# A change to a kernel

A Trainium2 kernel in raw Bass. Each change is traced through the code before it is run; then its result is given, and at the end why.

## The inputs

From the reference program:

~~~python
D_MODEL = 1024
BATCH = 1
SEQ = 512
DEPTH = 2
DEC_BATCH = 8
DEC_SEQ = 8
PAST_LEN = 256
PAGE_SIZE = 128
HEAD_DIM = 64
N_MOBA_HEADS = 4
N_SWA_HEADS = 4
SWA_GROUPS = ((128, 1), (512, 4), (2048, 16))
N_SWA_GROUPS = len(SWA_GROUPS)
N_ATTN_HEADS = N_MOBA_HEADS + N_SWA_GROUPS * N_SWA_HEADS
ATTN_IN = 3 * N_ATTN_HEADS * HEAD_DIM
ATTN_OUT = (N_MOBA_HEADS + N_SWA_HEADS) * HEAD_DIM
MOBA_BLOCK = 256
MOBA_TOPK = 3
Q_BLOCK = 128
ROPE_THETA = 10000.0
GLA_HEADS = 4
GLA_DK = D_MODEL // 2 // GLA_HEADS
GLA_DV = D_MODEL // GLA_HEADS
GLA_RANK = 16
GLA_TAU = 16.0
GLA_CHUNK = 64
GLA_IN = 2 * GLA_HEADS * GLA_DK + 2 * GLA_HEADS * GLA_DV
D_FF = 2816
CONV_W = 3
N_EVEN = (DEPTH + 1) // 2
N_ODD = DEPTH // 2
DN_ALPHA = (2.0 * DEPTH) ** 0.25
DN_BETA = (8.0 * DEPTH) ** -0.25
LN_EPS = 1e-5
RMS_EPS = 1e-6
kernel_name = "moba_dilated_gla_convffn_deepnorm_step"
~~~

The reference program's inputs, by name, type and shape:

~~~text
x_prompt: float32 [1, 512, 1024]
x_sample: float32 [8, 8, 1024]
cache_moba_kv: float32 [1, 20, 128, 2, 4, 64]
state_swa0_kv: float32 [1, 8, 128, 2, 4, 64]
state_swa1_kv: float32 [1, 8, 256, 2, 4, 64]
state_swa2_kv: float32 [1, 8, 256, 2, 4, 64]
state_gla: float32 [1, 8, 4, 128, 256]
state_ffn_conv: float32 [2, 8, 2, 5632]
page_table: int32 [8, 2]
attn_w_in: float32 [1, 1024, 3072]
attn_w_out: float32 [1, 512, 1024]
gla_w_in: float32 [1, 1024, 3072]
gla_w_a1: float32 [1, 1024, 16]
gla_w_a2: float32 [1, 16, 512]
gla_b_a: float32 [1, 512]
gla_norm_g: float32 [1, 256]
gla_w_out: float32 [1, 1024, 1024]
ln_mix_g: float32 [2, 1024]
ln_mix_b: float32 [2, 1024]
ffn_w_up: float32 [2, 1024, 5632]
ffn_conv_w: float32 [2, 3, 5632]
ffn_conv_b: float32 [2, 5632]
ffn_w_down: float32 [2, 2816, 1024]
ln_ffn_g: float32 [2, 1024]
ln_ffn_b: float32 [2, 1024]
~~~

## The kernel

This version passes the check below. Parts that the changes do not touch are left out, as marked.

~~~python
from contextlib import ExitStack
import concourse.bass as bass
from concourse import mybir
F32 = mybir.dt.float32
F32R = mybir.dt.float32r
I32 = mybir.dt.int32
U8 = mybir.dt.uint8
ALU = mybir.AluOpType
ACT = mybir.ActivationFunctionType
AXX = mybir.AxisListType.X
P = 128
D = 1024
KD = D // P
NP = 512
SEQS, T_NEW = 8, 8
NS = SEQS * T_NEW
NT = NP + NS
# ... lines 18 to 20 left out
HALF = 512
SPLIT = NT // 2
PRE = NP - SPLIT
HD = 64
PAGE = 128
DFF = 2816
# ... lines 27 to 32 stand in the diff
LN_EPS = 1e-5
RMS_EPS = 1e-6
ATT_SCALE = HD ** -0.5
GH, GK, GV = 4, 128, 256
NLEV = 7
TAU = 16.0
# ... lines 39 to 41 left out
GROUP_BLOCKS = [n_ // P for n_ in GROUP_KEPT]
# ... lines 43 to 48 left out
KEY_BLOCKS = [(GROUP_AT[g_] + GROUP_KEPT[g_], NS, g_, None) for g_ in range(4)]
# ... lines 50 to 54 left out
UNITS = ([("attn_in", c, NTILE) for c in range(12)] + [("attn_out", c, NTILE) for c in range(2)]
         + [("up0", j, 4) for j in range(NJ)] + [("down0", c, NTILE) for c in range(2 * len(DOWN_GROUPS))]
         + [("gla_qk", c, 4) for c in range(4)] + [("gla_a1", 0, 2)] + [("gla_vr", c, NTILE) for c in range(8)]
         + [("gla_out", c, NTILE) for c in range(4)]
         + [("up1", j, 4) for j in range(NJ)] + [("down1", c, NTILE) for c in range(2 * len(DOWN_GROUPS))])
UNIT_NO = {(k, c): n for n, (k, c, _) in enumerate(UNITS)}
STEPS_BEFORE = [sum(s for _, _, s in UNITS[:n]) for n in range(len(UNITS) + 1)]
# ... lines 62 to 73 left out
def norm_steps(stage):
    m = len(NORM_UNITS[stage])
    return [(c, t) for c in range(m - 2) for t in range(NTILE)] + [(m - 2 + a, t) for a, t in PAIR]
def norm_sums(stage):
    per_half = len(NORM_UNITS[stage]) // 2
    return [(c // per_half, t) for c, t in norm_steps(stage) if c % per_half == per_half - 1]
def unit_width(n):
    kind, c, _ = UNITS[n]
# ... lines 82 to 109 left out
        self.sem, self.n = sem, 0
# ... lines 111 to 113 left out
def build_program(nc, io):
    with ExitStack() as ctx:
        def sb(name, shape, dt=F32):
            return ctx.enter_context(nc.sbuf_tensor(name, shape, dt))
        def sem(name):
            return ctx.enter_context(nc.semaphore(name))
# ... lines 120 to 122 left out
        SLOT = NT + NS
# ... lines 124 to 129 left out
        ident = at_place("ident", [P, P], 27648)
# ... lines 131 to 140 left out
        ps = ctx.enter_context(nc.psum_tensor("ps", [P, 8, HALF], F32))
        TURN = (5, 6)
# ... lines 143 to 190 left out
        pair_pT = [cut(region, 0, 14 * P).rearrange("p (b c) -> p b c", b=14) for region in (attn_side, attn_side2)]
# ... lines 192 to 199 left out
        side = cut(arena, 12672, 2 * DFF)
        feat = cut(arena, 18304, 2 * NJ * SIDE).rearrange("p (v j r) -> p v j r", v=2, j=NJ)
# ... lines 202 to 262 left out
        turned = sem("turned")
        turned_out = sem("turned_out")
# ... lines 265 to 275 left out
        probs = sem("probs")
        spread_ready = sem("spread_ready")
        inverse_ready = sem("inverse_ready")
        valued = sem("valued")
# ... lines 280 to 292 left out
        soT_ready = sem("soT_ready")
        x_again = [sem(f"x_again{t}") for t in range(NTILE)]
        gb_loaded = sem("gb_loaded")
        z_read = sem("z_read")
        ln_var = sem("ln_var")
# ... lines 298 to 303 stand in the diff
        silu_done = sem("silu_done")
        tail_ready = sem("tail_ready")
        tail_turned = sem("tail_turned")
        tail_out = sem("tail_out")
        tail_stored = sem("tail_stored")
# ... lines 309 to 340 left out
        sq_done = sem("sq_done")
        go_read = sem("go_read")
        gs_read = sem("gs_read")
        y_ready = sem("y_ready")
        y_stored = sem("y_stored")
# ... lines 346 to 352 stand in the diff
            return p < CLASSES
        def prob_blocks(p):
            kind, at, _ = PASSES[p]
            if kind == "class":
                return [(0, at, 2), (P, at, 3)]
            k0 = max(0, at - 1)
            return [(kt * P, kt, 0) for kt in range(at + 1)] + [(HALF + (kt - k0) * P, kt, 1) for kt in range(k0, at + 1)]
        P_BATCH = [-(-len(prob_blocks(p)) // 4) for p in range(len(PASSES))]
        def probs_before(p):
            return 2 * p if is_class(p) else 2 * CLASSES + 4 * (p - CLASSES)
        def events(p):
            return [p] if is_class(p) else [CLASSES + 2 * (p - CLASSES) + g for g in range(2)]
        SCORES_READ = 2 * (CLASSES + 2 * PAIRS)
        PROBS_DONE = probs_before(len(PASSES))
        TO_ROWS, TO_COLS = {4: 0, 7: 1}, {5: 0, 8: 1}
        UP0 = TURNS_X + TURNS_QK
        SP_BATCH = -(-len(KEY_BLOCKS) // 4)
        batches = []
        for p in range(len(PASSES)):
# ... lines 372 to 378 stand in the diff
                batches += [("rows", TO_ROWS[p])]
            if p in TO_COLS:
                batches += [("cols", TO_COLS[p])]
# ... lines 382 to 398 stand in the diff
            return ps[:, n // 4 % 2 * 2 + bank, part * GV:part * GV + GV]
        def sample_of(i):
            return (i - PQ) // 2 + 4 * ((i - PQ) % 2)
        def head_out_place(n, rows):
            return ps[0:rows, (5, 6, 7, 4)[n % 4], 0:GV]
# ... lines 404 to 407 left out
        def unit_source(n):
            kind, c, _ = UNITS[n]
# ... lines 410 to 412 left out
            elif kind == "attn_out":
                w, k0, kn, c0, cn = io["attn_w_out"][0], 0, 4, c * HALF, HALF
            elif kind in ("down0", "down1"):
                w = io["ffn_w_down"][int(kind[-1])]
                (k0, kn), c0, cn = DOWN_GROUPS[c % len(DOWN_GROUPS)], c // len(DOWN_GROUPS) * HALF, HALF
            elif kind == "gla_qk":
# ... lines 419 to 427 left out
        def _(sp):
# ... lines 429 to 437 left out
            sp.dma_start(ident[:, :], io["ident"]).then_inc(ident_loaded, 16)
            for t in range(NTILE):
# ... lines 440 to 442 left out
                elif t == 2:
# ... lines 444 to 484 left out
                sp.dma_start(s_mask[tile][:, at + P:SCORE_COLS], given[:, at + 2 * P:S_COLS]).then_inc(smask_loaded, 16)
            sp.wait_ge(steps, STEPS_BEFORE[12])
            for s in range(4):
                load_values(s)
            load_keys((1, 0))
            sp.wait_ge(v_stored, V_STORES)
            sp.wait_ge(valued, 11)
            load_values(4)
            sp.wait_ge(valued, 14)
            load_values(5)
            sp.wait_ge(turned, KEYS_TURNED[0, 0])
            load_keys((1, 1))
            load_keys((1, 3))
            load_values(6)
            load_values(7)
            sp.wait_ge(turned, KEYS_TURNED[0, 2])
            load_keys((1, 2))
# ... lines 502 to 505 left out
            for step, tiles in (((1, 1), (0,)), ((1, 2), (2, 3)), ((1, 3), (1,))):
                sp.wait_ge(turned, KEYS_TURNED[step])
                for t in tiles:
                    load_x(t, x_again)
            def load_ln(n, which, l):
                for a, v in enumerate((io[f"ln_{which}_g"], io[f"ln_{which}_b"])):
                    sp.dma_start(gb_of[n][:, a, :], v[l:l + 1, :].partition_broadcast(P)
                                 .rearrange("q o c -> q (o c)")).then_inc(gb_loaded, 16)
            def ffn_up(l):
                for a, (r0, rn, src) in enumerate((
# ... lines 516 to 518 left out
                    sp.dma_start(side[r0:r0 + rn, :], src).then_inc(side_loaded, 16)
                base = UNIT_NO[(f"up{l}", 0)]
                with sp.Fori(0, NJ // 2) as i:
# ... lines 522 to 529 left out
            def ffn_down(l, extra):
# ... lines 531 to 533 left out
                sp.wait_ge(conv_step, (l + 1) * NJ * 13)
                load_ln(2 * l + 1, "ffn", l)
                for i, n in enumerate(range(base + 2, base + 12 + extra)):
# ... lines 537 to 557 left out
            for h in range(GH):
                if h == 0:
                    sp.wait_ge(lev_prod, GH * LEV_ALL)
                elif h == 1:
# ... lines 562 to 576 left out
        def _(pe):
            batch = Count(turned)
            def turn(pieces):
                bank = TURN[batch.n % 2]
                if batch.n >= 2:
                    pe.wait_ge(turned_out, batch.n - 1)
                if batch.n - 2 in LO_BATCHES:
                    pe.wait_ge(x_lo, LO_BATCHES.index(batch.n - 2) + 1)
                for col, src in pieces:
                    rows, cols = src.shape
                    last = pe.transpose(ps[0:cols, bank, col:col + rows], src, ident[0:rows, 0:rows])
                last.then_inc(turned, batch.one())
# ... lines 589 to 596 left out
            def three_products(out, lhs, rhs, ks, first, last):
                for i in range(ks):
                    for a, b in ((0, 0), (0, 1), (1, 0)):
                        mm = pe.matmul(out, lhs(i, a), rhs(i, b), start=first and i == 0 and a + b == 0,
                                       stop=last and i == ks - 1 and a == 1)
                return mm
            def project(n, t, k0, kn, first, last):
                parts = xTh, xTl
                w = of_unit(w_hi, n, kn), of_unit(w_lo, n, kn)
                if t == PQ:
                    for i in range(kn):
                        for b in range(2):
                            mm = pe.matmul(ps[:, t, :], xTh[:, k0 + i, NP:SLOT], w[b][:, i, :],
                                           start=first and i + b == 0, stop=last and i == kn - 1 and b == 1)
                    mm.then_inc(steps, 1)
# ... lines 612 to 624 left out
            def turn_rope(r):
# ... lines 626 to 628 left out
                turn([(j * P, roped_buf[0:n, r % 3, j * P:(j + 1) * P]) for j in range(4)])
            for n in range(12):
                c, late = divmod(n, 2)
                unit_here(n)
                for t in range(NTILE):
                    if n == 0:
                        pe.wait_ge(turned_out, 2 * t + 2)
                        lo_here(0, 2 * t + 2)
                    elif not late and c <= 4:
                        pe.wait_ge(qk_read, (c - 1) * NTILE + t + 1)
                    elif not late:
# ... lines 640 to 646 left out
            def pair_buffer(p):
                return pair_scores[(p + 1) % 2]
            def scores_of(p, e):
                kind, at, pair = PASSES[p]
                if e == 0:
                    pe.wait_ge(turned_out, UP0)
# ... lines 653 to 657 left out
                if kind == "class":
                    for g in (2, 3):
                        for b in range(2):
                            rows, c = slice(HD * b, HD * b + HD), 2 * g + pair
                            mm = pe.matmul(ps[:, 2 * (e % 2) + b, (g - 2) * P:(g - 1) * P], qkT[rows, c, q0:q1],
                                           qkT[rows, 8 + c, q0:q1], start=True, stop=True)
                else:
                    g = e % 2
                    k0 = max(0, at - 1) * P if g else 0
                    for b in range(2):
                        rows, c = slice(HD * b, HD * b + HD), 2 * g + pair
                        mm = pe.matmul(ps[:, 2 * (e % 2) + b, 0:q1 - k0], qkT[rows, c, q0:q1],
                                       qkT[rows, 8 + c, k0:q1], start=True, stop=True)
# ... lines 671 to 677 stand in the diff
                _, _, pair = PASSES[p]
                blocks = prob_blocks(p)
                bank = (4, 7)[p % 2]
                if p >= 2 and is_class(p - 2):
                    pe.wait_ge(o_classed, p - 1)
                elif p >= 2:
                    pe.wait_ge(o_made, p - 2 - CLASSES + 1)
                seen = 0
                for merged in range(2):
                    mine = [i for i, blk in enumerate(blocks) if is_class(p) and merged == 0 or not is_class(p) and blk[2] == merged]
                    for i in mine:
# ... lines 689 to 699 stand in the diff
                pe.wait_ge(inverse_ready, q + 1)
                turn([(0, rden[:, q % 4, :])])
            def spread_scales(p):
                pe.wait_ge(turned_out, batch_of("scales", p) + 1)
                pe.wait_ge(spread_ready, 1)
                bank = TURN[batch.n % 2]
                pe.wait_ge(turned_out, batch.n - 1)
                for k in range(3):
                    mm = pe.matmul(ps[:, bank, k * P:(k + 1) * P], spread_of[:, k, :], scale_rows, start=True, stop=True)
                mm.then_inc(turned, batch.one())
            def stats_to_rows(pair):
                pe.wait_ge(probs, probs_before(PQ * (pair + 1)))
                turn([(r * P, class_stat[:, PQ * pair + r, :]) for r in range(PQ)])
            def stats_to_cols(pair):
                pe.wait_ge(turned_out, batch_of("rows", pair) + 1)
                turn([(4 * t, stat_rows[:, t * P:(t + 1) * P]) for t in range(PQ)])
            scores_of(0, 0)
            scores_of(1, 1)
            for p in range(len(PASSES)):
                turn_probs(p, 0)
                if p and not is_class(p - 1):
                    spread_scales(p - 1)
# ... lines 722 to 731 stand in the diff
                    stats_to_rows(TO_ROWS[p])
                if p in TO_COLS:
                    stats_to_cols(TO_COLS[p])
            spread_scales(len(PASSES) - 1)
            def turn_keys(step):
                tile, g = step
                pe.wait_ge(k_cached[step], 64 * (1 + (g == 0)))
                blocks = [(s4, pair, b) for s4 in range(4) for pair in range(2) for b in range(GROUP_BLOCKS[g])]
                for i in range(0, len(blocks), 4):
                    turn([(j * P, key_places[step][:, s4, b, pair * P:pair * P + P])
                          for j, (s4, pair, b) in enumerate(blocks[i:i + 4])])
            def sample_scores_of(step):
                tile, g = step
                pe.wait_ge(turned_out, KEYS_TURNED[step])
# ... lines 746 to 750 left out
                for pair in range(2):
                    for s4 in range(4):
                        rows = slice(32 * s4, 32 * s4 + 32)
                        pe.matmul(ps[rows, g, 0:past], qz[:, 2 * g + pair, 4 * tile + s4].rearrange("p h q -> p (h q)"),
                                  kcT[g % 2][:, s4, pair, 0:past], start=pair == 0, stop=pair == 1, tile_position=(0, 32 * s4))
                for pair in range(2):
                    mm = pe.matmul(ps[:, g, past:past + NS],
                                   qz[:, 2 * g + pair, 4 * tile:4 * tile + 4].rearrange("p s h q -> p (s h q)"),
                                   qkT[:, 8 + 2 * g + pair, NP:NT], start=pair == 0, stop=pair == 1)
                mm.then_inc(sc_done, 1)
            def turn_sample_probs(tile):
                pe.wait_ge(probs, PROBS_DONE + 2 * tile + 2)
                for b0 in range(0, len(KEY_BLOCKS), 4):
                    turn([(j * P, sample_scores[tile][:, col:col + kn]) for j, (col, kn, _, _) in enumerate(KEY_BLOCKS[b0:b0 + 4])])
            def sample_values(tile):
# ... lines 766 to 770 left out
                pe.wait_ge(turned_out, KEYS_TURNED[KEY_STEPS[-1]] + SP_BATCH * (tile + 1))
                for merged in range(2):
                    mine = [i for i, b in enumerate(KEY_BLOCKS) if (b[2] > 0) == bool(merged)]
                    cols = slice(256 * merged, 256 * merged + 256)
                    for i in mine:
                        _, kn, g, cb = KEY_BLOCKS[i]
                        if cb is None:
                            pe.matmul(ps[:, 4, cols], sample_pT(tile, i)[0:NS, :], v_tok[0:NS, PQ, g * 256:g * 256 + 256],
                                      start=i == mine[0], stop=False, skip_group_check=True)
                            continue
                        for s4 in range(4):
                            rows = slice(32 * s4, 32 * s4 + 32)
                            mm = pe.matmul(ps[rows, 4, cols], sample_pT(tile, i)[:, rows], values_of[4 * tile + s4][:, cb, :], start=False,
                                           stop=i == mine[-1], skip_group_check=True, tile_position=(0, 32 * s4))
                mm.then_inc(spv_done, 1)
            def pick_heads(tile):
                pe.wait_ge(so_scaled, 2 * tile + 2)
                rows_of = ident[:, :].rearrange("p (s h q) -> p s h q", s=4, h=4)
                for c in range(4):
                    for b in range(2):
                        mm = pe.matmul(ps[HD * b:HD * b + HD, 7, tile * P + 32 * c:tile * P + 32 * c + 32]
                                       .rearrange("p (s q) -> p s q", s=4),
                                       o_tok[:, c * P + HD * b:c * P + HD * b + HD], rows_of[:, :, 2 * (c % 2) + b, :],
                                       start=True, stop=True, tile_position=(0, HD * b))
                mm.then_inc(so_turned, 1)
            for i, step in enumerate(KEY_STEPS):
# ... lines 797 to 800 left out
                    sample_scores_of(KEY_STEPS[i - 1])
            sample_scores_of(KEY_STEPS[-1])
            turn_sample_probs(0)
            sample_values(0)
            turn_sample_probs(1)
            pick_heads(0)
# ... lines 807 to 816 stand in the diff
                    n = NORM_UNITS[stage][c]
                    half, g = divmod(c, len(groups(0)))
                    k0, kn = groups(c)[g]
                    unit_here(n)
                    if before_tile is not None:
                        before_tile(c, t)
                    if half == 1 and g == 0:
                        pe.wait_ge(z_read, 2 * stage * NTILE + sums.index((0, t)) + 1)
                    project(n, t, k0, kn, g == 0, g == len(groups(0)) - 1)
                    for before, at in enumerate(TURN_STEPS):
                        if stage < 3 and (c, t) == norm_steps(stage)[at]:
                            pe.wait_ge(ln_done, stage * NTILE + before + 1)
# ... lines 829 to 833 left out
            def after_ln(stage, tiles):
                for t in tiles:
                    pe.wait_ge(ln_done, stage * NTILE + t + 1)
                    turn_x(t)
            def run_here(m, stage, first_batch):
                if m == 0:
                    lo_here(first_batch, 6)
                elif m == 1:
# ... lines 842 to 850 stand in the diff
                parts = xTh, xTl
                def up(j, u, first):
                    slot = (base + u) % 2
                    w = [part[:, slot, :].rearrange("p (v k c) -> p v k c", v=2, k=KD) for part in (w_hi, w_lo)]
                    pe.wait_ge(lo_done, j + (base + 1))
                    for m, (v, run) in enumerate(UP_RUNS):
                        if not first:
                            pe.wait_ge(ext_ready, j * 4 + (l * NJ * 4 - 3 + m))
                        else:
                            run_here(m, 2 * l, BATCH_LN2 if l else BATCH_LN0)
                        three_products(ps[:, m, 0:SPLIT], lambda k, a: w[a][:, v, k, :],
                                       lambda k, b: parts[b][:, k, run * SPLIT:(run + 1) * SPLIT], KD, True, True).then_inc(steps, 1)
                def turn_tail(j, u, first):
                    pe.wait_ge(tail_ready, j + (l * NJ + 1))
                    if not first:
                        pe.wait_ge(tail_out, j + (l * NJ - 1))
                    for v in range(2):
                        mm = pe.transpose(ps[0:TAIL, TURN[u], v * P:v * P + P], tl[:, u, v, :], ident[:, :])
                    mm.then_inc(tail_turned, 1)
# ... lines 870 to 872 left out
                with pe.Fori(1, NJ // 2) as i:
# ... lines 874 to 877 left out
                pe.wait_ge(ext_ready, (l + 1) * NJ * 4)
                def rows_here(c, t):
                    pe.wait_ge(h_lo, h_count(l, c, t))
                    if (c, t) == (1, 0):
                        turn_tail(NJ - 1, 1, False)
                products_before_norm(2 * l + 1, lambda c: [(4 * (c % 2), kn) for _, kn in DOWN_GROUPS], rows_here)
                pe.wait_ge(tail_out, (l + 1) * NJ)
# ... lines 885 to 888 left out
            def feature_major(i, kn, lhs, rhs, done):
# ... lines 890 to 892 left out
                for k in range(kn):
                    mm = pe.matmul(ps[:, b, 0:SPLIT], lhs(k), rhs(k, SPLIT, NT), start=k == 0, stop=k == kn - 1)
                mm.then_inc(done, 1)
            parts = xTh, xTl
            for c in range(GH):
# ... lines 898 to 900 left out
                for run in range(2):
                    for a in range(2):
                        i = 2 * c + a
                        if c == 0:
                            run_here(2 * run + a, 1, BATCH_LN1)
                        elif run == 0:
# ... lines 907 to 922 left out
            def level_products(m):
# ... lines 924 to 930 left out
                for c in range(PQ):
                    mm = pe.matmul(ps[:, TURN[m % 2], c * P:(c + 1) * P], kk[:, c * P:(c + 1) * P], qq[:, c * P:(c + 1) * P],
                                   start=True, stop=True)
                mm.then_inc(lev_prod, 1)
# ... lines 935 to 940 left out
            def turn_keys_of(h, part):
# ... lines 942 to 947 left out
                if part == 0:
                    for c in range(3):
                        mm = pe.transpose(ps[:, 7, NS + c * P:NS + (c + 1) * P], g_k[:, h, c * P:(c + 1) * P], ident[:, :])
                else:
                    pe.transpose(ps[:, 7, NS:NS + P], g_k[:, h, 3 * P:NP], ident[:, :])
                    mm = pe.transpose(ps[0:NS, 7, NS + P:NS + 2 * P], g_k[:, h, NP:NT], ident[:, :])
                mm.then_inc(keys_turned, 1)
# ... lines 955 to 971 left out
            def state_product(h, i, lhs, rhs):
# ... lines 973 to 975 left out
                mm = pe.matmul(state_place(n), lhs, rhs, start=True, stop=True)
                if n % 2:
                    mm.then_inc(gs_done, 1)
            for h in range(GH):
# ... lines 980 to 987 left out
                for c in range(PQ):
# ... lines 989 to 996 left out
                    mm = pe.matmul(place, att[h][:, c * P:(c + 1) * P], g_v[:, c, h * GV:(h + 1) * GV],
                                   start=True, stop=c == 0)
                    if c >= 1:
                        pe.wait_ge(gs_read, h * HEAD_STEPS + c)
                        mm = pe.matmul(place, g_q[:, h, c * P:(c + 1) * P], g_state[(c - 1) % 2],
                                       start=False, stop=True)
                    mm.then_inc(go_done, 1)
# ... lines 1004 to 1011 left out
                for b in range(2):
                    for s in (b, 4 + b, 2 + b, 6 + b):
                        at = 32 * (s // 4) + NS * (s % 4 // 2)
                        mm = pe.matmul(place[at:at + 32], g_qz[par][:, s, :], g_sst[h][:, s, :], start=at >= NS and b == 0, stop=b == 1,
                                       skip_group_check=True, tile_position=(0, at))
                mm.then_inc(go_done, 1)
# ... lines 1018 to 1028 left out
            def y_here(c, t):
                if c == 0:
                    if t + 1 < NTILE:
                        turn_y(t + 1)
                    pe.wait_ge(turned_out, BATCH_Y + 2 * t + 2)
                    lo_here(BATCH_Y, 2 * t + 2)
# ... lines 1035 to 1037 left out
        def _(act):
            batch = Count(turned_out)
            def take(dst, src_view):
                act.wait_ge(turned, batch.n + 1)
                act.activation(dst, src_view(ps[:, TURN[batch.n % 2], :]), ACT.Copy).then_inc(turned_out, batch.one())
            def take_x(t):
                r0, n = TILES[t]
                for half in range(2):
                    take(xTh[:, half * 4:half * 4 + 4, r0:r0 + n],
                         lambda b: b.rearrange("p (j c) -> p j c", j=4)[:, :, 0:n])
            def split_hi(n):
# ... lines 1049 to 1052 left out
                act.activation(w_hi[:, n % 2, 0:a], raw[:, n % 2, 0:a], ACT.Copy).then_inc(hi_done, 1)
            take_x(0)
            split_hi(0)
            for t in range(1, 4):
                take_x(t)
            split_hi(1)
            take_x(4)
            for n in range(12):
# ... lines 1061 to 1063 left out
                for t in range(NTILE):
                    if c >= 4 and late:
                        rows = TILES[t][1]
                        act.wait_ge(steps, steps_at("attn_in", n, t))
                        act.activation(v_tok[0:rows, t, (c - 4) * HALF:(c - 3) * HALF], ps[0:rows, t, :],
                                       ACT.Copy).then_inc(low_half if t == PQ else v_read, 1)
                    r = c * NTILE + t - 2
                    if late == (t >= 2) and 0 <= r < 4 * NTILE:
                        rc, rt = divmod(r, NTILE)
                        r0, rn = TILES[rt]
                        if rc % 2 and rt < PQ:
                            take(qkT[:, 4 * rc:4 * rc + 4, 0:NP].rearrange("p c (r j) -> p c j r", r=PQ)[:, :, 32 * rt:32 * rt + 32, :],
                                 lambda b: b.rearrange("p (c j r) -> p c j r", c=4, r=PQ))
                            continue
                        take(qkT[:, 4 * rc:4 * rc + 4, r0:r0 + rn],
                             lambda b: b.rearrange("p (j c) -> p j c", j=4)[:, :, 0:rn])
            def exps(p, b):
                kind, at, pair = PASSES[p]
                buf = pair_scores[(p + 1) % 2][:, b]
                act.wait_ge(nm_ready, p + 1)
                if kind == "class":
                    act.activation(buf[:, 0:2 * P], buf[:, 0:2 * P], ACT.Exp, bias=class_nm[:, p, b:b + 1], scale=ATT_SCALE,
                                   accum_out=class_stat[:, p, 2 + b:3 + b]).then_inc(probs, 1)
                    return
                q = (p - CLASSES) % 4
                act.activation(class_exp[:, q, b:b + 1], tile_stat[:, pair, at, b:b + 1], ACT.Exp, bias=nm[:, q, 2 + b:3 + b],
                               scale=ATT_SCALE)
                width = (at + 1) * P
                act.activation(buf[:, 0:width], buf[:, 0:width], ACT.Exp, bias=nm[:, q, b:b + 1], scale=ATT_SCALE,
                               accum_out=den[:, q, b:b + 1]).then_inc(probs, 1)
                end = HALF + min(width, 2 * P)
                act.activation(buf[:, HALF:end], buf[:, HALF:end], ACT.Exp, bias=nm[:, q, 2 + b:3 + b], scale=ATT_SCALE,
# ... lines 1096 to 1101 stand in the diff
                    k = min(4, nblk - b0)
                    take(pair_pT[b][:, b0:b0 + k, :], lambda bank: bank.rearrange("p (j c) -> p j c", j=4)[:, 0:k, :])
            def take_spread(p):
                q = p - CLASSES
                if q >= 1:
                    act.wait_ge(o_made, q)
                take(o_scale, lambda bank: bank[:, 0:3 * P])
            def take_class_out(p):
                _, r, pair = PASSES[p]
                act.wait_ge(valued, p + 1)
                act.activation(o_class[:, pair, :].rearrange("p (j r) -> p r j", r=PQ)[:, r, :], ps[:, (4, 7)[p % 2], 0:P],
                               ACT.Copy).then_inc(o_classed, 1)
            def round_out(p):
                _, qi, pair = PASSES[p]
                act.wait_ge(o_made, p - CLASSES + 1)
                act.activation(xTh[:, pair:pair + 3:2, qi * P:(qi + 1) * P], o_pair.rearrange("p (m c) -> p m c", m=2),
                               ACT.Copy).then_inc(o_hi, 1)
            exps(0, 0)
            exps(0, 1)
            for p in range(len(PASSES)):
# ... lines 1122 to 1128 stand in the diff
                if is_class(p):
                    take_class_out(p)
                else:
                    if not is_class(p - 1):
                        round_out(p - 1)
                    take(scale_rows, lambda bank: bank[0:6, 0:P])
                if p in TO_ROWS:
                    take(stat_rows.rearrange("a (j r) -> a r j", r=PQ), lambda bank: bank[0:4, :].rearrange("a (r j) -> a r j", r=PQ))
                if p in TO_COLS:
                    take(tile_stat[:, TO_COLS[p], :, :], lambda bank: bank[:, 0:4 * PQ].rearrange("p (t a) -> p t a", t=PQ))
            take_spread(len(PASSES) - 1)
            round_out(len(PASSES) - 1)
            def take_keys(i):
# ... lines 1142 to 1145 left out
                if GROUP_BLOCKS[g] == 2:
                    for s4 in range(4):
                        take(kcT[g % 2][:, s4, :, :], lambda b: b.rearrange("p (a n) -> p a n", a=2))
                else:
                    for s4 in (0, 2):
                        take(kcT[g % 2][:, s4:s4 + 2, :, :], lambda b: b.rearrange("p (s a n) -> p s a n", s=2, a=2))
            def sample_exps(tile):
                act.wait_ge(nm_ready, len(PASSES) + 1 + tile)
                for merged, (a, b) in enumerate(((0, 320), (320, SCORE_COLS))):
                    act.activation(sample_scores[tile][:, a:b], sample_scores[tile][:, a:b], ACT.Exp,
                                   bias=snm[:, tile, merged:merged + 1], scale=ATT_SCALE,
                                   accum_out=sden[:, tile, merged:merged + 1]).then_inc(probs, 1)
            def take_sample_probs(tile):
                take(qkT[0:NS, 3 * tile, 0:NP], lambda b: b[0:NS, :])
                take(qkT[:, 3 * tile + 1, 0:NP], lambda b: b)
                take(qkT[:, 3 * tile + 2, 0:2 * P], lambda b: b[:, 0:2 * P])
            def round_sample_out(tile):
                act.wait_ge(so_turned, tile + 1)
                act.activation(xTh[:, 0:4, NP + 32 * tile:NP + 32 * tile + 32],
                               ps[:, 7, tile * P:tile * P + P].rearrange("p (c n) -> p c n", c=4), ACT.Copy).then_inc(so_hi, 1)
            act.wait_ge(valued, len(PASSES))
# ... lines 1167 to 1178 left out
            def ln_roots(stage):
                for t in range(NTILE):
                    n = TILES[t][1]
                    act.wait_ge(ln_var, stage * NTILE + t + 1)
                    act.activation(ln_sd[0:n, t, 0:1], ln_mv[0:n, t, 1:2], ACT.Sqrt, bias=eps_ln[0:n, 0:1]).then_inc(ln_root, 1)
                    if stage == 3:
                        continue
                    if t < 2:
                        take_x(t)
                    elif t == 2:
                        split_hi(NORM_UNITS[stage][-1] + 1)
# ... lines 1190 to 1204 stand in the diff
                    slot = (base + u + 1) % 2
                    act.wait_ge(raw_loaded[slot], (j - u) * 16 + 32 * ((base + u + 1) // 2 + 1))
                    act.wait_ge(steps, j * 4 + STEPS_BEFORE[base])
                    act.activation(w_hi[:, slot, :], raw[:, slot, :], ACT.Copy).then_inc(hi_done, 1)
                    if not first:
                        act.wait_ge(conv_step, j * 13 + (l * NJ * 13 - 13))
                        act.wait_ge(tail_ready, j + (l * NJ - 1))
                    act.activation(fj[:, u, :, :], feat[:, :, bass.ds(j, 1), :].rearrange("p v o r -> p v (o r)"), ACT.Copy)
                    for v in range(2):
                        act.activation(ext_s[:, u, v, :, 0:2], feat[:, v, bass.ds(j, 1), 0:2 * SEQS].rearrange("p o (s r) -> p s (o r)", r=2), ACT.Copy)
                    for m, (v, run) in enumerate(UP_RUNS):
                        act.wait_ge(steps, j * 4 + (STEPS_BEFORE[base] + 1 + m))
                        if run == 0:
                            act.activation(ext[:, u, v, 2:2 + SPLIT], ps[:, m, 0:SPLIT], ACT.Copy).then_inc(ext_ready, 1)
                        else:
                            act.activation(ext[:, u, v, 2 + SPLIT:2 + NP], ps[:, m, 0:PRE], ACT.Copy)
                            act.activation(ext_s[:, u, v, :, 2:10], ps[:, m, PRE:SPLIT].rearrange("p (s t) -> p s t", s=SEQS),
                                           ACT.Copy).then_inc(ext_ready, 1)
                def silu(j, u):
                    act.wait_ge(conv_step, j * 13 + (l * NJ * 13 + 6))
                    act.activation(conv_y[:, u, 1, :], conv_y[:, u, 1, :], ACT.Silu).then_inc(silu_done, 1)
                def take_tail(j, u):
                    act.wait_ge(tail_turned, j + (l * NJ + 1))
                    dst = side[0:TAIL, :].rearrange("r (v c) -> r v c", v=2)[:, :, bass.ds(j * P, P)]
                    act.activation(dst, ps[0:TAIL, TURN[u], 0:2 * P].rearrange("r (v c) -> r v c", v=2), ACT.Copy).then_inc(tail_out, 1)
# ... lines 1230 to 1234 left out
                with act.Fori(1, NJ // 2 - 1) as i:
# ... lines 1236 to 1241 left out
                copy_up(NJ - 2, 0, False)
                silu(NJ - 2, 0)
                take_tail(NJ - 3, 1)
                copy_up(NJ - 1, 1, False)
                first_unit = UNIT_NO[(f"down{l}", 0)]
                groups = len(DOWN_GROUPS)
                def h_split(c):
                    k0, kn = DOWN_GROUPS[c % groups]
                    act.wait_ge(conv_step, (l * NJ + k0 + kn) * 13)
                    if c == 0:
                        act.wait_ge(steps, STEPS_BEFORE[first_unit])
                        for r0, n in TILES:
                            act.activation(xTh[:, 0:kn, r0:r0 + n], hT[:, 0:kn, r0:r0 + n], ACT.Copy).then_inc(h_hi, 1)
                        return
                    act.wait_ge(steps, STEPS_BEFORE[max(first_unit, first_unit + c - 1)])
                    act.activation(xTh[:, 4 * (c % 2):4 * (c % 2) + kn, 0:NT], hT[:, k0:k0 + kn, :], ACT.Copy).then_inc(h_hi, 1)
                h_split(0)
                silu(NJ - 1, 1)
                take_tail(NJ - 2, 0)
                for c in range(2 * groups - 1):
                    split_hi(first_unit + c + 1)
                    h_split(c + 1)
                    if c == 0:
                        take_tail(NJ - 1, 1)
# ... lines 1266 to 1324 left out
            for i in range(8):
                c, late = divmod(i, 2)
                for t in range(NTILE):
# ... lines 1328 to 1350 left out
                    act.activation(dst, ps[0:n, t, :], ACT.Copy).then_inc(low_half if t == PQ else tok_read, 1)
# ... lines 1352 to 1359 left out
            def scale_by_root(h):
                act.wait_ge(rs_ready, h + 1)
                for t in range(NTILE):
# ... lines 1363 to 1365 left out
                    act.activation(r, r, ACT.Copy, scale=g_rs[0:n, t, h:h + 1]).then_inc(y_ready, 1)
            for h in range(GH):
# ... lines 1368 to 1373 left out
                act.activation(o_sum_of[0:NS, :], head_out_place(h * NTILE + PQ, NS), ACT.Copy).then_inc(o_low, 1)
# ... lines 1375 to 1392 left out
        def _(dve):
# ... lines 1394 to 1403 left out
            def batch_lo(b, k0, r0, n, places):
                dve.wait_ge(turned_out, b + 1)
# ... lines 1406 to 1409 left out
            def x_los(first_batch, t):
                r0, n = TILES[t]
                for half in range(2):
# ... lines 1413 to 1420 left out
                    batch_lo(LO_BATCHES[LO_BATCHES.index(first_batch) + 2 * t + half], k0, r0, n, places)
# ... lines 1422 to 1428 left out
            for r in range(4 * NTILE):
# ... lines 1430 to 1446 left out
                dve.tensor_tensor(a4, ps[0:n, t, :].rearrange("p (h d) -> p h d", h=8),
                                  cos_t[0:n, t:t + 1, :].to_broadcast([n, 8, HD]), ALU.mult)
# ... lines 1449 to 1453 left out
                if r >= 3:
                    dve.wait_ge(turned, TURNS_X + r - 2)
# ... lines 1456 to 1469 left out
            def take_scores(p, e):
                kind, at, _ = PASSES[p]
                dve.wait_ge(s_ready, e + 1)
                for b in range(2):
                    bank, buf = ps[:, 2 * (e % 2) + b, :], pair_scores[(p + 1) % 2][:, b]
                    if kind == "class":
                        dve.tensor_tensor_reduce(buf[:, 0:2 * P], bank[:, 0:2 * P], class_mask, 1.0, LOWEST, ALU.add, ALU.max,
# ... lines 1477 to 1479 left out
                    full = 256 if g else 512
                    width = min((at + 1) * P, full)
                    acc = mx[:, (p - CLASSES) % 4, 2 * g + b:2 * g + b + 1]
                    dve.tensor_tensor_reduce(buf[:, g * HALF:g * HALF + width], bank[:, 0:width],
                                             masks[:, MASK_AT[g] + full - width:MASK_AT[g] + full],
# ... lines 1485 to 1491 stand in the diff
                        dve.wait_ge(k_stored[i], stores_[i])
                take_scores(p, events(p)[0])
            def last_scores(p):
                kind, at, pair = PASSES[p]
                if kind == "class":
# ... lines 1497 to 1502 left out
                dve.wait_ge(turned_out, batch_of("cols", pair) + 1)
                dve.tensor_tensor(mx[:, q, 2:4], mx[:, q, 2:4], tile_stat[:, pair, at, 0:2], ALU.max).then_inc(vec, vs.one())
                settle()
                dve.tensor_scalar(nm[:, q, :], mx[:, q, :], -ATT_SCALE, None, ALU.mult).then_inc(nm_ready, 1)
            def invert(p):
                _, at, pair = PASSES[p]
                q = (p - CLASSES) % 4
                dve.wait_ge(probs, probs_before(p + 1))
                dve.tensor_tensor(class_den[:, q, :], tile_stat[:, pair, at, 2:4], class_exp[:, q, :], ALU.mult).then_inc(vec, vs.one())
# ... lines 1512 to 1517 left out
            def scale_out(p):
                _, qi, pair = PASSES[p]
                dve.wait_ge(turned_out, batch_of("spread", p) + 1)
# ... lines 1521 to 1524 left out
                dve.tensor_tensor(o_scale[:, 256:384], o_class[:, pair, qi * P:(qi + 1) * P], o_scale[:, 256:384],
# ... lines 1526 to 1528 left out
            def rest_of_out(p):
                _, qi, pair = PASSES[p]
                dve.wait_ge(o_hi, p - CLASSES + 1)
                dve.tensor_tensor(xTl[:, pair:pair + 3:2, qi * P:(qi + 1) * P], o_pair.rearrange("p (m c) -> p m c", m=2),
                                  xTh[:, pair:pair + 3:2, qi * P:(qi + 1) * P].bitcast(F32), ALU.subtract).then_inc(o_lo, 1)
# ... lines 1534 to 1536 left out
            dve.tensor_copy(spread_of.rearrange("a k (b d) -> a (k b) d", b=2),
                            ident[0:6, 0:6].rearrange("a (n o) -> a n o", o=1).to_broadcast([6, 6, HD])).then_inc(spread_ready, 1)
            for p in range(len(PASSES)):
                if not is_class(p):
                    invert(p)
                if p + 1 < len(PASSES):
                    last_scores(p + 1)
                if p and not is_class(p - 1):
                    scale_out(p - 1)
                if p + 2 < len(PASSES):
                    first_scores(p + 2)
                if p and not is_class(p - 1):
                    rest_of_out(p - 1)
            scale_out(len(PASSES) - 1)
            rest_of_out(len(PASSES) - 1)
            dve.wait_ge(smask_loaded, 96)
            dve.wait_ge(turned, BATCH_BEFORE_SAMPLE)
# ... lines 1554 to 1564 left out
            def scale_sample_out(tile):
                dve.wait_ge(probs, PROBS_DONE + 2 * (tile + 1))
# ... lines 1567 to 1600 left out
            def normalise(stage, t):
# ... lines 1602 to 1604 left out
                dve.wait_ge(ln_var, stage * NTILE + t + 1)
                if t == 0:
                    dve.wait_ge(gb_loaded, 32 * (stage + 1))
                x = x_tok[0:n, t, :]
                dve.scalar_tensor_tensor(x, x, ln_mv[0:n, t, 0:1], gb_of[stage][0:n, 0, :], ALU.subtract, ALU.mult).then_inc(vec, vs.one())
                dve.wait_ge(ln_root, stage * NTILE + t + 1)
                dve.reciprocal(ln_sd[0:n, t, 1:2], ln_sd[0:n, t, 0:1]).then_inc(vec, vs.one())
                settle()
                dve.scalar_tensor_tensor(x, x, ln_sd[0:n, t, 1:2], gb_of[stage][0:n, 1, :], ALU.mult, ALU.add).then_inc(ln_done, 1)
# ... lines 1614 to 1653 left out
            def conv(j, u, l, first, amid=None):
# ... lines 1655 to 1659 left out
                for v in (1, 0):
# ... lines 1661 to 1663 left out
                    dve.wait_ge(ext_ready, j * 4 + (l * NJ * 4 + (3 if v else 4)))
# ... lines 1665 to 1676 left out
                if not first:
                    dve.wait_ge(tail_turned, j + (l * NJ - 1))
# ... lines 1679 to 1683 left out
                dve.wait_ge(silu_done, j + (l * NJ + 1))
# ... lines 1685 to 1713 left out
            def blocks(x, ncol, half):
# ... lines 1715 to 1844 left out
            def bring_state(h, c):
                n = h * HEAD_STEPS + c
                dve.wait_ge(gs_done, n // 2 + 1)
                bank = state_place(n)
                if c == 0:
                    if h == 0:
                        dve.wait_ge(q_scaled, GH)
                    dve.tensor_copy(g_state[0], bank).then_inc(gs_read, 1)
# ... lines 1853 to 1903 left out
        def _(pool):
# ... lines 1905 to 1931 left out
            pool.wait_ge(turned_out, UP0)
# ... lines 1933 to 1949 left out
            def ffn(l):
# ... lines 1951 to 1953 left out
                pool.wait_ge(tail_out, (l + 1) * NJ)
                pool.dma_start(io["ffn_p"][l, 0], side[0:2, :]).then_inc(tail_stored, 16)
                pool.dma_start(io["ffn_s"][l].rearrange("s r c -> (s r) c"), side[2:TAIL, :]).then_inc(tail_stored, 16)
# ... lines 1957 to 2012 left out
def shape_constants():
# ... lines 2014 to 2032 left out
    for g in range(4):
# ... lines 2034 to 2036 left out
        seen = (back % dil == 0) & ((back <= 128 * dil) | (g == 0))
# ... lines 2038 to 2069 left out
~~~

## The check

Each version is built for the chip and then run in the instruction-level simulator with its race detector on. The run must end, and the outputs must be finite and agree with the reference within bounds. A version can fail by a data race, a semaphore race, a deadlock, NaN or inf, wrong values, a read of memory that it has not written, or a refusal by the build. The simulator fills memory that was never written with NaN and refuses most reads of bytes that still belong to an earlier tile. The race detector takes semaphore waits and drains, with what follows from them, as order. Queue order serves between TensorE's matmuls and transposes, except in the row-tile case below; on another engine it does not order a compute instruction's write after an earlier compute instruction's read, whatever the distance. It also counts as data races, when nothing orders them, two engines on one PSUM bank and 32-partition quadrant, reads included; two matmuls from different row tiles of one tiling mode into one bank and quadrant; and two Pool instructions in which different Q7 cores both read or both write the same 16 partitions, the cores being counted from each operand's start partition. A wait on an engine's compute instruction covers its earlier compute instructions. Most reads of SBUF or PSUM bytes last written under another tensor's name are refused, padding included.

## Change 1, to the kernel above

~~~diff
--- before.py
+++ after.py
@@ -27,6 +27,7 @@
 NJ = DFF // P
 DOWN_GROUPS = [(k0, min(4, NJ - k0)) for k0 in range(0, NJ, 4)]
 SIDE = 2 * SEQS + 4
+SIDE_BANKS = (7, 4)
 UP_RUNS = [(1, 0), (0, 0), (1, 1), (0, 1)]
 TAIL = 2 + 2 * SEQS
 ALPHA = (2.0 * 2) ** 0.25
@@ -298,6 +299,8 @@
         ln_root = sem("ln_root")
         ln_done = sem("ln_done")
         side_loaded = sem("side_loaded")
+        side_turned = sem("side_turned")
+        side_taken = sem("side_taken")
         pads_zero = sem("pads_zero")
         ext_ready = sem("ext_ready")
         conv_step = sem("conv_step")
@@ -346,7 +349,7 @@
         TURNS_X = 2 * NTILE
         TURNS_QK = 4 * NTILE
         PASSES = [("class", r, pair) for pair in range(2) for r in range(PQ)]
-        PASSES += [("tile", qi, pair) for qi, pair in ((3, 0), (2, 0), (3, 1), (2, 1), (1, 0), (1, 1), (0, 0), (0, 1))]
+        PASSES += [("tile", qi, pair) for qi, pair in ((2, 0), (0, 0), (3, 0), (1, 0), (3, 1), (0, 1), (2, 1), (1, 1))]
         CLASSES = 2 * PQ
         PAIRS = 2 * PQ
         def is_class(p):
@@ -372,7 +375,8 @@
             batches += [("probs", p, 0)] * P_BATCH[p]
             if p and not is_class(p - 1):
                 batches += [("spread", p - 1)]
-            batches += [("probs", p, 1)] * P_BATCH[p]
+            if not is_class(p):
+                batches += [("probs", p, 1)] * P_BATCH[p]
             if not is_class(p):
                 batches += [("scales", p)]
             if p in TO_ROWS:
@@ -382,17 +386,18 @@
         batches += [("spread", len(PASSES) - 1)]
         def batch_of(*which):
             return UP0 + batches.index(which)
+        def probs_turned(p):
+            return batch_of("probs", p, 0 if is_class(p) else 1) + P_BATCH[p]
         BATCH_BEFORE_SAMPLE = UP0 + len(batches)
         KEYS_TURNED = {step: BATCH_BEFORE_SAMPLE + sum(2 * GROUP_BLOCKS[g] for _, g in KEY_STEPS[:i + 1])
                        for i, step in enumerate(KEY_STEPS)}
         BATCH_LN0 = KEYS_TURNED[KEY_STEPS[-1]] + 2 * SP_BATCH
-        BATCH_LN1 = BATCH_LN0 + TURNS_X + 2
+        BATCH_LN1 = BATCH_LN0 + TURNS_X
         BATCH_GLA = BATCH_LN1 + TURNS_X
         BATCH_Y = BATCH_GLA
         BATCH_LN2 = BATCH_Y + TURNS_X
         LO_BATCHES = ([b for b in range(TURNS_X)]
-                      + [b0 + b + (2 if b0 in (BATCH_LN0, BATCH_LN2) and b >= 8 else 0)
-                         for b0 in (BATCH_LN0, BATCH_LN1, BATCH_Y, BATCH_LN2) for b in range(TURNS_X)])
+                      + [b0 + b for b0 in (BATCH_LN0, BATCH_LN1, BATCH_Y, BATCH_LN2) for b in range(TURNS_X)])
         def state_place(n):
             j = n % 4
             bank, part = (j // 2, j % 2) if n % HEAD_STEPS < PQ else (j % 2, j // 2)
@@ -671,7 +676,10 @@
                 mm.then_inc(s_ready, 1)
             def turn_probs(p, b):
                 blocks = prob_blocks(p)
-                pe.wait_ge(probs, probs_before(p) + (b + 1 if is_class(p) else 2 * b + 2))
+                pe.wait_ge(probs, probs_before(p) + 2 * b + 2)
+                if is_class(p):
+                    turn([((2 * a + j) * P, pair_buffer(p)[:, a, col:col + P]) for a in range(2) for j, (col, _, _) in enumerate(blocks)])
+                    return
                 for i in range(0, len(blocks), 4):
                     turn([(j * P, pair_buffer(p)[:, b, col:col + P]) for j, (col, _, _) in enumerate(blocks[i:i + 4])])
             def values(p):
@@ -689,11 +697,11 @@
                         _, kt, g = blocks[i]
                         if i // 4 >= seen:
                             seen = i // 4 + 1
-                            pe.wait_ge(turned_out, batch_of("probs", p, 1) + seen)
+                            pe.wait_ge(turned_out, probs_turned(p) - P_BATCH[p] + seen)
                         for b in range(2):
                             at = (2 * g + pair) * P + HD * b
                             mm = pe.matmul(ps[HD * b:HD * b + HD, bank, merged * P:merged * P + P], v_tok[:, kt, at:at + HD],
-                                           pair_pT[b][:, i, :], start=i == mine[0], stop=i == mine[-1], tile_position=(0, HD * b))
+                                           pair_pT[p % 2][:, 2 * b + i, :] if is_class(p) else pair_pT[b][:, i, :], start=i == mine[0], stop=i == mine[-1], tile_position=(0, HD * b))
                 mm.then_inc(valued, 1)
             def turn_scales(p):
                 q = p - CLASSES
@@ -722,10 +730,11 @@
                 if p + 1 < len(PASSES):
                     for e in events(p + 1)[1:]:
                         scores_of(p + 1, e)
-                turn_probs(p, 1)
-                values(p)
+                if not is_class(p):
+                    turn_probs(p, 1)
                 if p + 2 < len(PASSES):
                     scores_of(p + 2, events(p + 2)[0])
+                values(p)
                 if not is_class(p):
                     turn_scales(p)
                 if p in TO_ROWS:
@@ -807,10 +816,12 @@
             sample_values(1)
             pick_heads(1)
             pe.wait_ge(o_lo, PAIRS)
-            def turn_sides(l):
+            def turn_side(l, v):
                 pe.wait_ge(side_loaded, 48 * (l + 1))
-                for v in range(2):
-                    turn([(j * SIDE, side[0:SIDE, (v * NJ + j) * P:(v * NJ + j + 1) * P]) for j in range(NJ)])
+                for j in range(NJ):
+                    mm = pe.transpose(ps[:, SIDE_BANKS[v], j * SIDE:(j + 1) * SIDE],
+                                      side[0:SIDE, (v * NJ + j) * P:(v * NJ + j + 1) * P], ident[0:SIDE, 0:SIDE])
+                mm.then_inc(side_turned, 1)
             def products_before_norm(stage, groups, before_tile=None):
                 sums = norm_sums(stage)
                 for c, t in norm_steps(stage):
@@ -842,9 +853,11 @@
                     after_ln(stage, [3])
                 elif m == 2:
                     if stage % 2 == 0:
-                        turn_sides(stage // 2)
+                        turn_side(stage // 2, 0)
                     after_ln(stage, [4])
-                    pe.wait_ge(turned_out, first_batch + TURNS_X + (0 if stage % 2 else 2))
+                    if stage % 2 == 0:
+                        turn_side(stage // 2, 1)
+                    pe.wait_ge(turned_out, first_batch + TURNS_X)
                     lo_here(first_batch, TURNS_X)
             def ffn(l):
                 base = UNIT_NO[(f"up{l}", 0)]
@@ -1096,6 +1109,11 @@
                                accum_out=den[:, q, 2 + b:3 + b]).then_inc(probs, 1)
             def take_probs(p, b):
                 nblk = len(prob_blocks(p))
+                if is_class(p):
+                    if p >= 2:
+                        act.wait_ge(valued, p - 1)
+                    take(pair_pT[p % 2][:, 0:4, :], lambda bank: bank.rearrange("p (j c) -> p j c", j=4))
+                    return
                 if p >= 1 and b == 0:
                     act.wait_ge(valued, p)
                 for b0 in range(0, nblk, 4):
@@ -1122,7 +1140,8 @@
                 take_probs(p, 0)
                 if p and not is_class(p - 1):
                     take_spread(p - 1)
-                take_probs(p, 1)
+                if not is_class(p):
+                    take_probs(p, 1)
                 if p + 1 < len(PASSES):
                     exps(p + 1, 0)
                     exps(p + 1, 1)
@@ -1190,15 +1209,19 @@
                         take_x(2)
                     elif t == 3:
                         take_x(3)
-                        if stage % 2 == 0:
-                            take_sides()
+                    elif stage % 2:
+                        take_x(4)
                     else:
+                        take_side(stage // 2, 0)
                         take_x(4)
-            def take_sides():
-                for v in range(2):
-                    take(feat[:, v, :, :].rearrange("p j r -> p (j r)"), lambda b: b[:, 0:NJ * SIDE])
+                        take_side(stage // 2, 1)
+            def take_side(l, v):
+                act.wait_ge(side_turned, 2 * l + v + 1)
+                act.activation(feat[:, v, :, :].rearrange("p j r -> p (j r)"), ps[:, SIDE_BANKS[v], 0:NJ * SIDE],
+                               ACT.Copy).then_inc(side_taken, 1)
             def ffn(l):
                 act.wait_ge(turned_out, batch.n)
+                act.wait_ge(side_taken, 2 * (l + 1))
                 act.wait_ge(pads_zero, l + 1)
                 base = UNIT_NO[(f"up{l}", 0)]
                 def copy_up(j, u, first):
@@ -1485,7 +1508,7 @@
                                              1.0, LOWEST, ALU.add, ALU.max, acc).then_inc(s_read, 1)
             def first_scores(p):
                 if p >= 2:
-                    dve.wait_ge(turned, batch_of("probs", p - 2, 1) + P_BATCH[p - 2])
+                    dve.wait_ge(turned, probs_turned(p - 2))
                 elif p == 1:
                     dve.wait_ge(turned, UP0)
                     for i in range(ROPED):
~~~

### Trace

1. The hunks in order.
- New constant `SIDE_BANKS = (7, 4)` and new semaphores `side_turned` and `side_taken`.
- Tile passes reordered to (2,0),(0,0),(3,0),(1,0),(3,1),(0,1),(2,1),(1,1).
- A class pass now has one probability batch instead of two. `probs_turned` is added, and the LN0/LN2 bases lose the two side batches.
- `turn_probs` packs both heads of a class pass into one bank, and `values` reads `pair_pT[p % 2][:, 2 * b + i, :]`.
- The PE loop moves `scores_of(p + 2, ...)` ahead of `values(p)`.
- `turn_side` transposes into banks 7 and 4 outside the TURN ring, and `run_here` calls it around tile 4.
- ACT: `take_probs` has a class branch, and `take_side` fills `feat`.
- DVE: `first_scores` waits on `probs_turned(p - 2)`.

2. Class packing. The blocks of pass p are columns 0 and P, so a=0,1 and j=0,1 fill columns 0, 128, 256 and 384, exactly one 512-column bank. ACT copies this to blocks 0..3 of `pair_pT[p % 2]`. `values` reads block 2b+i: head 1, block 1 is block 3, which matches column 384. `turn_probs` waits for `probs` >= 2p+2, so both exps are done: 2 for p=0, 16 for p=7.

3. Can the packed copy overwrite blocks still being read? Pass 2 writes `pair_pT[0]` after `valued >= 1`, which is pass 0. Pass 7 waits for 6, so pass 5 has ended. Pass 8 takes the tile branch and waits for 8, so all class products are over. Closed by `act.wait_ge(valued, p - 1)` and the tile wait.

4. Batch counts. PE and ACT both follow probs 0, spread, probs 1 (tiles only), scales, rows, cols. For a class pass `probs_turned(p)` is its index + 1. The wait in `values` becomes that minus 1 plus seen=1, the same number. For tile (3,0), P_BATCH = 2 (6 blocks), and the wait is the first b=1 index + 1, then + 2. Batch counts for at = 2, 1, 0 are 2, 1, 1. Everything recomputes from PASSES.

5. Does the earlier `scores_of(p + 2)` close a cycle? Its first event reuses the banks of the event two earlier. For classes that is event p. For tiles it is the first event of p+1, which DVE reads in trip p-1. DVE needs `turned` for pass p-1 there, which PE has already issued. DVE's `first_scores(p + 2)` waits for the turns of p, and these precede the scores on PE. No cycle appears in the printed waits. The middle lines of `scores_of` are left out.

6. Statistics. Pair 1 columns are turned at p=8, and the first pair 1 tile is now p=12 instead of 10, so its `cols` wait is met. `tile_stat` is indexed by pair and at, so the reorder keeps its meaning. Outputs go to `xTh` by qi and pair, so order is immaterial there.

7. What else counts passes by number? SP has literal waits that the diff leaves alone: `sp.wait_ge(v_stored, V_STORES)`, `sp.wait_ge(valued, 11)`, `load_values(4)`, `sp.wait_ge(valued, 14)`, `load_values(5)`. `valued` rises once per pass, so 11 covers passes 0..10 and 14 covers 0..13.
- Old order: pass 10 is (3,1), the last tile with at=3, and pass 13 is (1,1), the last with at >= 1.
- New order: pass 10 is (3,0) and pass 13 is (0,1). Passes 12 (3,1), 14 (2,1) and 15 (1,1) come later than the counts suggest.

8. Which bytes do these loads overwrite? The placement of `values_of` is left out, but printed facts bound it. The loads wait for `v_stored`, the stores of new values, and for `valued`, the products that read `v_tok`. `take_sample_probs` has 4+4+2 blocks, four of them the new-token blocks, so one sample has six past blocks of 256 columns, or 1536. A `v_tok` tile has 1024 columns. Tile passes read only groups 0 and 1, columns 0:512, and class passes read 512:1024. After old pass 10, tile 3 in full and the upper half of tile 2 are free: 1024 + 512 = 1536. After old pass 13, the lower half of tile 2 and all of tile 1 are free: again 1536. Both literals and both sizes fit slots inside `v_tok` for samples 4 and 5. This is an inference, but a tight one.

9. Follow the new order with that layout. At `valued` = 11, SP may start the DMA of sample 4 over `v_tok[:, 3]`. PE at p=12, (3,1), reads `v_tok[:, kt, at:at + HD]` with kt = 0..3 for merged 0 and kt = 2, 3 for merged 1. At `valued` = 14, sample 5 goes over tiles 1 and 2, while p=14 reads kt = 0..2 and p=15 reads kt = 0, 1. Does any wait hold SP until 13 or 16? The intervening lines of SP are the two waits only. PE's `values(12)` waits for `turned_out` and `o_made`, neither raised by SP. The old counts no longer cover these reads, so a DMA write and PE reads stay unordered.

10. Side transposes. NJ*SIDE = 22*20 = 440 columns fits a bank. The up products use banks 0..3, apart from 4 and 7. Bank 4 is written after `after_ln(stage, [4])`, hence after tile 4's norm. Bank 7 was last read in stage 0 by `rest_of_sample_out` on DVE; PE has waited for its `soT_ready` by then. `side_turned` reaches 1, 2, then 3, 4, matching `2 * l + v + 1`, and `ffn` waits for 2(l+1). ACT takes side 0, x 4, side 1 in the PE's issue order, so no deadlock. Both banks are written by PE and read by ACT, which the Trainium skill allows.

11. LN bases: with the side batches outside the ring, 10 turns per stage remain, and `LO_BATCHES` loses the +2 accordingly.

12. The packed classes and side banks hold. The reorder leaves `valued` 11 and 14 stale: the sample value loads may overwrite `v_tok` while later tile passes read it. The race detector should report that unordered DMA write and PE read before any output comparison. Wrong values would be the secondary consequence. The residual doubt is the unprinted placement.

Verdict before the run: it fails with a data race (chance of passing: 10 in 100).

### Result

The version failed with a data race.

~~~text
RaceCondition: Single-core race (core 0)
READ(arena_61) without proper synchronization with prior op WRITE(arena_61) that updates v_cached1 to 48, but this READ only waited on v_cached1 >= 0. The prior op is SDMA packets on HWDGE queue of SP (qSPDynamicHW) engines 0,1,2,3,4,5,6,7,8,9,10,11,12,13,14,15 (#87 on engine 0).
Prior Instruction I-528 :  SP DMACopy out=[dt.float32@arena_61_set+3072:[[25168, 128], [1, 256]]] in=[dt.float32@in_state_swa0_kv_set+262400:[[512, 128], [1, 256]]] queue=qSPDynamicHW mode=Copy oob_is_err=True cce_op=AluOpType.bypass single_packet=False ant_dge_precooked=True  update:S[v_cached1]+=16
Current Instruction I-2189 :  PE Matmult out=[dt.float32@ps_set+2048:[[4096, 64], [1, 128]]] in=[dt.float32@attn_side_62_set+384:[[2560, 128], [1, 128]], dt.float32@arena_61_set+3200:[[25168, 128], [1, 64]]] start_tensor_calc=False stop_tensor_calc=True tile_size=(128, 64) tile_position=(0, 0) 
~~~

## Trying a fix

Step 9 found it. I-528 loads sample 4's swa0 values at arena+3072, start of `v_tok` tile 3; I-2189 is pass 12's kt=3 read, pair 1, at 3072+128. The reordered PASSES need counts 13 for sample 4 and 16 for sample 5.

~~~diff
--- before.py
+++ after.py
@@ -494,7 +494,7 @@
             load_keys((1, 0))
             sp.wait_ge(v_stored, V_STORES)
-            sp.wait_ge(valued, 11)
+            sp.wait_ge(valued, 13)
             load_values(4)
-            sp.wait_ge(valued, 14)
+            sp.wait_ge(valued, 16)
             load_values(5)
             sp.wait_ge(turned, KEYS_TURNED[0, 0])
~~~

After 13 only (0,1), (2,1) and (1,1) remain, a subset of the passes left after the old 11; after 16 none remains, so each load is covered whatever the exact layout. No cycle is likely: the passes need nothing printed that SP issues later, and its following waits on `turned` come after all passes anyway. A second fault, hidden so far in the side banks or in left-out lines, is the remaining risk. Chance of passing: 84 in 100.

The patched version passed the check.

The pass confirms 13 and 16 together; neither was tested alone, and the patched version was not run on a chip. The patch cures the fault and keeps the change. Sample 4's load can now overlap only the last three passes, and sample 5's load none. "start of `v_tok` tile 3" rests on a left-out placement, and "16 for sample 5" on a left-out layout: both are likely, and the message names only sample 4's load.

## Why change 1 failed

The check takes semaphore waits as order, and a DMA write and a PE read of the same bytes need such a wait between them. Before the change, `sp.wait_ge(valued, 11)` covered pass 10, then (3, 1), the last with query tile 3. After the change (3, 1) is pass 12, which the count 11 leaves out, so the load of sample 4 is not ordered after that pass's reads. The Trainium skill's architecture overview calls unsynchronised access to the same memory a real hazard, so a chip could multiply by cached values; not run.

The trace in hindsight. The trace's forecast was right: steps 7 and 9 decided it. Step 1 is false in "the LN0/LN2 bases lose the two side batches": the edited base is `BATCH_LN1`, now `BATCH_LN0 + TURNS_X`; `BATCH_LN0` falls by 8 through the class batches, and `BATCH_LN2` inherits both changes. Step 8 guessed a left-out placement; the write at 3072 supports it for sample 4. The second fault, sample 5 after 14, is likely but not in the message. Step 10 rested on left-out lines for bank 7's earlier readers; the patched version keeps that code and passes.

To carry over. When a change reorders passes, look up each literal semaphore count that other queues wait for and recompute which passes it now covers, above all before a DMA that reuses a buffer those passes read.
